# A change to a kernel

A Trainium2 kernel in raw Bass. Each change is traced through the code before it is run; then its result is given, and at the end why.

## The inputs

From the reference program:

~~~python
D_MODEL = 1024
BATCH = 1
SEQ = 256
DEPTH = 2
GRID_W = 64
CTX_LEN = 256
FNET_GROUPS = 4
FNET_GROUP_DIM = 128
FNET_WIDTH = FNET_GROUPS * FNET_GROUP_DIM
NA_HEADS = 8
NA_HEAD_DIM = 64
NA_WIDTH = NA_HEADS * NA_HEAD_DIM
NA_KH = 8
NA_KW = 16
NA_SCALE = NA_HEAD_DIM ** -0.5
MLA_HEADS = 8
MLA_Q_LORA = 256
MLA_KV_LORA = 128
MLA_NOPE_DIM = 64
MLA_ROPE_DIM = 32
MLA_V_DIM = 64
MLA_WIDTH = MLA_HEADS * MLA_V_DIM
MLA_SCALE = (MLA_NOPE_DIM + MLA_ROPE_DIM) ** -0.5
ATTN_BLOCK = 128
ROPE_BASE = 10000.0
N_BRANCH = 3
BRANCH_DIM = 512
FFN_HIDDEN = -(-8 * D_MODEL // (3 * 256)) * 256
NORM_EPS = 1e-5
DEEPNORM_ALPHA = (2 * DEPTH) ** 0.25
DEEPNORM_BETA = (8 * DEPTH) ** -0.25
IN_SIZES = (FNET_WIDTH, NA_WIDTH, NA_WIDTH, NA_WIDTH, MLA_Q_LORA, MLA_KV_LORA, MLA_ROPE_DIM, N_BRANCH * D_MODEL)
IN_DIM = int(sum(IN_SIZES))
IN_OFFSETS = [int(v) for v in np.cumsum(IN_SIZES)[:-1]]
N_MIXERS = 2
N_LAYERS_A = (DEPTH + N_MIXERS - 1) // N_MIXERS
LRU_WIDTH = D_MODEL
def setup_inputs(seed=0):
    out = dict(first_inputs(seed))
    for name, value in second_inputs(seed + 1).items():
        if name != "x":
            out[name + "_2"] = value
    return out
def setup_inputs(seed=0):
    import zlib
    import numpy as np
    out = dict(_drawn_inputs(seed))
    spreads = {}
    factors = {'c_ctx': 3.597,
     'b_mod': 3.173,
     'mla_q_norm_g': 8.0,
     'mla_kv_norm_g': 8.0,
     'w_qr': 4.685,
     'na_rpb': 8.0,
     'norm_mix_g_2': 3.459,
     'lru_b_y_2': 8.0,
     'lru_b_in_2': 6.433,
     'lru_conv_b_2': 5.9,
     'lru_b_a_2': 8.0,
     'lru_b_x_2': 8.0,
     'lru_b_out_2': 22.759,
     'norm_ffn_g_2': 3.703,
     'pool_scale_2': 4.201}
    for name, (base, spread) in spreads.items():
        noise = np.random.default_rng([zlib.crc32(name.encode()), seed]).standard_normal(out[name].shape)
        drawn = base * np.exp(spread * noise) if base else spread * noise
        out[name] = jnp.asarray(drawn.astype(out[name].dtype))
    for name, factor in factors.items():
        out[name] = (out[name] * factor).astype(out[name].dtype)
    return out
~~~

## The kernel

This version passes the check below. Parts that the changes do not touch are left out, as marked.

~~~python
from contextlib import ExitStack
import numpy as np
import concourse.bass as bass
from concourse import mybir
F32 = mybir.dt.float32
F32R = mybir.dt.float32r
ALU = mybir.AluOpType
ACT = mybir.ActivationFunctionType
AX = mybir.AxisListType
P = 128
D = 1024
KT = D // P
SEQ = 256
CTX = 256
TOK = SEQ + CTX
GRID_W = 64
HEADS = 8
KW = 16
NA_SCALE = 64 ** -0.5
MLA_SCALE = 96 ** -0.5
LN_EPS = 1e-5
# ... lines 22 to 25 left out
RPB_RUN = 5 * 31 + GRID_W
# ... lines 27 to 71 left out
        rows = slice(half * P, half * P + P)
        at = C_DFT + 256 + half * SEQ
# ... lines 74 to 76 left out
        behind = n[None, :] - n[:, None]
# ... lines 78 to 88 left out
class Counts:
    def __init__(self, eng, sems, own, dry=False):
        self.eng, self.sems, self.names, self.dry = eng, sems, own, dry
        self.start = {n: 0 for n in sems}
        self.count = {n: 0 for n in own}
        self.turn, self.stride = None, {}
        self.bank = {}
# ... lines 96 to 103 left out
    def at(self, name, further=0):
        return self.value(name, self.start[name] + further)
    def own(self, name):
        return self.value(name, self.count[name])
    def up(self, name, by=1):
        assert name in self.names, name
# ... lines 110 to 125 stand in the diff
           "spread_done", "values_half", "gate_filled"],
    "pool": ["pool_done", "gated_done", "square_added"],
}
def build(nc, A, out, const):
    stack = ExitStack()
    offset = [16512]
# ... lines 132 to 139 left out
        return nc.alloc_sbuf_tensor_at(name, list(shape), dt, offset=at)
    X = sb("X", [P, KT, TOK])
    def pair(name, rows):
        n = rows * TOK
        both = sb(name, [P, 2 * n + 64], F32R)
        def at(shift):
            return [both[:, j * n + shift:(j + 1) * n + shift].rearrange("p (k t) -> p k t", k=rows) for j in range(2)]
# ... lines 147 to 149 left out
    SH = sb("SH", [P, 4, KT, P], F32R)
    SL = sb("SL", [P, 4, KT, P], F32R)
    RAW = [sb(f"RAW{p}", [P, KT, 2 * P]) for p in range(2)]
    SIDE = sb("SIDE", [P, KT, 512])
    YH_AT, YB, *Y_IN = pair("YB", 4)
# ... lines 155 to 160 stand in the diff
    MODROW = sb("MODROW", [P, 512])
    DER = sb("DER", [P, 12, KT])
    SM = sb("SM", [P, 16])
    SIDESUM = sb("SIDESUM", [P, 16])
    REG = offset[0]
    def reg(name, at, shape, dt=F32):
        return sb(name, shape, dt, at=REG + 4 * at)
# ... lines 168 to 170 left out
    VROW = [MACC[:, j:j + 2, :].rearrange("p a b -> p (a b)").rearrange("p (a b) -> p a b", b=SEQ) for j in (4, 6, 0)]
    XROW = [X[:, 0:4, SEQ:TOK], None, X[:, 4:8, SEQ:TOK]]
    NQ = reg("NQ", 0, [P, 4, TOK])
# ... lines 174 to 191 left out
    GATE = reg("GATE", 11264, [P, 4, TOK])
# ... lines 193 to 196 left out
    S1 = reg("S1", 10240, [P, TOK])
# ... lines 198 to 202 left out
    NT = reg("NT", 0, [P, 2, TOK])
# ... lines 204 to 218 left out
    sem = {n: stack.enter_context(nc.semaphore(n)) for names in OWN.values() for n in names}
# ... lines 220 to 255 left out
        def __init__(self, mat, chunk, per_turn=0):
            self.mat, self.chunk, self.per_turn = mat, chunk, per_turn
        def at(self, K):
            return self.chunk if not self.per_turn or K.turn is None else K.turn * self.per_turn + self.chunk
# ... lines 260 to 269 left out
                e.wait_ge(sem["dve_read"], K.at("dve_read"))
# ... lines 271 to 276 left out
        def act(self, e, K, m):
            pass
# ... lines 279 to 308 left out
    class RowSums:
        flip_at = 2
        behind_gate = False
        def __init__(self, *spans, parts=None, late=False):
            self.spans = spans
            self.pieces = [(mat, first + j, vs) for mat, first, n, vs in spans for j in range(n)]
            self.halves = len(self.pieces) // 2
            self.rows = XROW if late else VROW
            self.parts = parts or {1: {0: (0,), 2: (1,)}, 2: {-1: (0,), 0: (1,), 1: (2,), 2: (3,)},
                                   3: {-1: (0, 1), 0: (2, 3), 1: (4,), 2: (5,)},
                                   4: {-1: (0, 1), 0: (2, 3), 1: (4, 5), 2: (6, 7)}}[self.halves]
        def slot(self, K, i):
            return (K.start["side_read"] + i) % 2
        def load(self, e, K, i, signal):
            mat, first, _ = self.pieces[2 * i]
# ... lines 324 to 326 left out
            src = wmod_t[mat].rearrange("(n p) k -> p n k", p=P)
            e.dma_start(SIDE[:, 4 * slot:4 * slot + 4, :].rearrange("p (n a) b -> p n (a b)", n=2), src[:, first:first + 2, :]) \
                .then_inc(K.up(f"{signal}{slot}_loaded", 16), 16)
        def sp(self, e, K, j):
            if K.s("side_rows"):
                e.wait_ge(sem["side_rows"], K.at("side_rows"))
            if K.s("qkv_done"):
                e.wait_ge(sem["qkv_done"], K.at("qkv_done"))
            if K.s("values_done"):
                e.wait_ge(sem["values_done"], K.at("values_done"))
            for i in range(min(2, self.halves)):
                self.load(e, K, i, "half")
        def act(self, e, K, m):
            if m + 2 < self.halves:
                self.load(e, K, m + 2, "later")
        def sums(self, e, K, m):
            for j in self.parts.get(m, ()):
                i, a = j // 2, j % 2
                slot = self.slot(K, i)
                if a == 0:
                    if i == 0:
# ... lines 348 to 354 stand in the diff
                for n, v in enumerate(vs):
                    last = n == len(vs) - 1
# ... lines 357 to 366 left out
        def dve(self, e, K, j):
            e.wait_ge(sem["side_read"], K.own("side_read"))
            at = 0
            for mat, first, n, vs in self.spans:
# ... lines 371 to 377 stand in the diff
    class Unit:
# ... lines 379 to 381 left out
        kt = KT
# ... lines 383 to 387 left out
        tokens = (0, TOK)
        nxt = None
# ... lines 390 to 395 stand in the diff
                     by_k=False, late=0, rows_at=0):
            self.w, self.cols, self.rhs_count, self.side, self.dst, self.scale = w, cols, rhs_count, side, dst, scale
            self.layer, self.col, self.h0, self.krow, self.per_turn, self.tile0 = layer, col, h0, krow, per_turn, tile0
# ... lines 399 to 410 left out
        def sp(self, e, K):
            if not self.loaded:
                self.load(e, K)
            if self.side:
                self.side.sp(e, K, 0)
# ... lines 416 to 433 stand in the diff
                early = self.kt - (3 if self.tokens == (0, SEQ) else 2)
                steps = [(m, k) for k in range(early) for m in range(4)]
                return steps + [(m, k) for m in range(4) for k in range(early, self.kt)]
            first = 2 if self.late else 0
# ... lines 438 to 441 left out
        def pe(self, e, K):
            waited = -1
            for m, k in self.order():
# ... lines 445 to 455 left out
                if k == 0:
                    e.wait_ge(sem["weight_low"], K.at("weight_low", m - 3))
# ... lines 458 to 485 left out
        def act(self, e, K):
            for m in range(4):
                if self.mid and m == 2:
# ... lines 489 to 498 stand in the diff
            for m in range(4):
# ... lines 500 to 507 left out
                if m == 3 and self.side:
# ... lines 509 to 516 stand in the diff
            pass
        def read_dve(self, e, K, m):
            pass
    class Columns(Unit):
        def src(self, K, p):
            c = self.cols[p]
            if self.per_turn and K.turn is not None:
                return rows(self.w)[:, self.krow:self.krow + self.kt, bass.ds(K.turn * self.per_turn + c, 256)]
            return rows(self.w)[:, self.krow:self.krow + self.kt, c:c + 256]
# ... lines 526 to 597 left out
    class Values(Columns):
# ... lines 599 to 609 left out
                        e.wait_ge(sem["weight_low"], K.at("weight_low", m1 - 4))
# ... lines 611 to 635 left out
        def read_act(self, e, K, m):
            e.activation(NV[:, m, :], PS[m][:, :], ACT.Copy).then_inc(K.up("act_read"), 1)
    class Branch(Columns):
        rows_tile = 2
        kt = 4
        read = "dddd"
        opened = None
        def read_dve(self, e, K, m):
# ... lines 644 to 646 left out
            if self.opened:
                gate = self.opened(m)[:, c0:c1]
                e.wait_ge(sem["gate_open"], K.at("gate_open", m - 3))
            else:
                gate = GATE[:, m, c0:c1]
                e.wait_ge(sem["act_read"], K.at("act_read", -4 + m + 1))
            if self.b == 0:
                e.tensor_tensor(acc, ps, gate, ALU.mult).then_inc(K.up("dve_read"), 1)
                return
            tmp = HT[:, m % 2, c0:c1]
            e.tensor_tensor(tmp, ps, gate, ALU.mult).then_inc(K.up("dve_read"), 1)
            e.wait_ge(sem["dve_read"], K.own("dve_read"))
            e.tensor_tensor(acc, acc, tmp, ALU.add).then_inc(K.up("dve_done"), 1)
            e.wait_ge(sem["dve_done"], K.own("dve_done"))
            if self.b == 2:
                high, low = H_IN[self.layer]
                e.tensor_copy(high[:, i, c0:c1], acc).then_inc(K.up("dve_done"), 1)
                e.wait_ge(sem["dve_done"], K.own("dve_done"))
                e.tensor_tensor(low[:, i, c0:c1], acc, high[:, i, c0:c1].bitcast(F32), ALU.subtract) \
# ... lines 666 to 689 stand in the diff
        def read_dve(self, e, K, m):
            i = self.tile0 + m
            c0, c1 = self.tokens
            if self.folded and m == 0:
                e.wait_ge(sem["pool_done"], K.at("pool_done"))
            for s, c in enumerate(range(c0, c1, SEQ)):
# ... lines 696 to 705 stand in the diff
        def read_act(self, e, K, m):
            t = self.tile0 + m - 1
            if not self.stats or t < 0:
                return
            c0, c1 = self.tokens
            e.wait_ge(sem["dve_read"], K.at("dve_read", m))
# ... lines 712 to 716 left out
            e.activation(to, X[:, t, c0:c1], ACT.Square).then_inc(K.up("tile_squared"), 1)
    class UpGated(Columns):
        read = "aadd"
        def src(self, K, p):
            w = rows(A["w_ffn_gate" if p == 0 else "w_ffn_up"][self.layer])
            if self.per_turn and K.turn is not None:
                return w[:, :, bass.ds(K.turn * self.per_turn + self.col, 256)]
            return w[:, :, self.col:self.col + 256]
        def read_act(self, e, K, m):
            if m < 2:
                c0, c1 = self.tokens
                e.wait_ge(sem["dve_read"], K.at("dve_read", m - 1))
                e.activation(SG[:, m, c0:c1], PS[m][:, 0:c1 - c0], ACT.Silu).then_inc(K.up("act_read"), 1)
# ... lines 730 to 736 left out
            e.tensor_tensor(HT[:, j, c0:c1], PS[m][:, 0:c1 - c0], SG[:, j, c0:c1], ALU.mult).then_inc(K.up("dve_read"), 1)
            e.wait_ge(sem["dve_read"], K.own("dve_read"))
# ... lines 739 to 743 left out
            e.wait_ge(sem["hidden_low"], K.own("hidden_low"))
    class UpSquared(Columns):
        read = "dddd"
        tokens = (0, SEQ)
# ... lines 748 to 755 left out
            e.wait_ge(sem["dve_read"], K.own("dve_read"))
# ... lines 757 to 759 left out
            e.tensor_tensor(low[:, h, 0:SEQ], ht, high[:, h, 0:SEQ].bitcast(F32), ALU.subtract).then_inc(K.up("hidden_low"), 1)
# ... lines 761 to 763 left out
        stats = False
        ready = ("hidden_low", True)
        def src(self, K, p):
            w, c = rows(self.w), self.cols[p]
            if self.per_turn and K.turn is not None:
                return w[:, bass.ds(K.turn * self.per_turn + self.krow, self.kt), c:c + 256]
            return w[:, self.krow:self.krow + self.kt, c:c + 256]
    class Norm:
        opening = None
        def __init__(self, tokens=(0, TOK), mean=True, write_x=True, to="a", eps=LN_EPS, stats=False, prep=None,
                     g=None, b=None, sc=None, sh=None, split=False,
                     summed=False, paired=False, home=1):
            self.tokens, self.mean, self.write_x, self.to, self.eps = tokens, mean, write_x, to, eps
            self.stats = stats
            self.summed, self.paired, self.home = summed, paired, home
            self.prep, self.g, self.b, self.sc, self.sh = prep, g, b, sc, sh
            self.split = split
        def sp(self, e, K):
            pass
# ... lines 783 to 804 left out
                        .then_inc(K.up("squares_added"), 1)
        def pe_sums(self, e, K):
# ... lines 807 to 813 stand in the diff
            e.wait_ge(sem[reader], K.value(reader, count))
            n = c1 - c0
            if self.mean:
# ... lines 817 to 822 left out
                ins = self.add_columns(e, 6, 0, SQR[:, 1, n:2 * n], False, True)
            else:
# ... lines 825 to 831 stand in the diff
            ins.then_inc(K.up("sums_done"), 1)
        def pe_spread(self, e, K):
# ... lines 834 to 866 left out
                e.tensor_scalar(var, var, 0.0, self.eps, ALU.max, ALU.add).then_inc(K.up("var_done"), 1)
                self.diagonals(e, K, MU, mu)
            else:
                e.tensor_scalar(var, squares, 1.0 / D, self.eps, ALU.mult, ALU.add).then_inc(K.up("var_done"), 1)
# ... lines 871 to 913 left out
        def centre(self, e, K, k):
# ... lines 915 to 924 left out
            else:
# ... lines 926 to 934 stand in the diff
            e.activation(var, var, ACT.Sqrt).then_inc(K.up("root_done"), 1)
        def act(self, e, K):
# ... lines 937 to 939 left out
            for k in range(KT):
                e.wait_ge(sem["centred"], K.at("centred", k - 1 if self.split else k + 1))
# ... lines 942 to 956 left out
                if self.stats:
# ... lines 958 to 960 left out
                    e.activation(A32[:, k % 2, c0:c1], X[:, k, c0:c1], ACT.Square).then_inc(K.up("normed_squared"), 1)
# ... lines 962 to 965 left out
    class Load:
        def sp(self, e, K):
            pass
        pe = dve = pool = sp
    class LoadTransform(Load):
        def act(self, e, K):
            if K.s("hidden_low"):
                e.wait_ge(sem["hidden_low"], K.at("hidden_low"))
# ... lines 974 to 993 stand in the diff
        def act(self, e, K):
            e.wait_ge(sem["input_low"], K.at("input_low"))
            flat = A["na_rpb"].rearrange("l h a b -> (l h a b)")
            for r in range(2):
                first = flat.offset + self.layer * 3720 + 464 - (10 - r) * 31 - 15 - 63
                src = bass.AP(flat.tensor, first, [[1, GRID_W], [465, HEADS], [1, RPB_RUN]])
                e.dma_start(RPB[64 * r:64 * r + 64, :, :], src).then_inc(K.up("rpb_loaded", 16), 16)
    class LoadLatentWeights(Load):
        def __init__(self, layer):
            self.layer = layer
        def act(self, e, K):
            e.wait_ge(sem["side_rows"], K.at("side_rows"))
            e.wait_ge(sem["side_read"], K.at("side_read"))
            w_uq, w_qr = (A[n][self.layer].rearrange("(k p) (h c) -> p k h c", p=P, h=HEADS) for n in ("w_uq", "w_qr"))
            for k in range(2):
                e.dma_start(W96[:, k, :, 0:64], w_uq[:, k]).then_inc(K.up("latent_w_loaded", 16), 16)
                e.dma_start(W96[:, k, :, 64:96], w_qr[:, k]).then_inc(K.up("latent_w_loaded", 16), 16)
            e.dma_start(WUK, A["w_uk"][self.layer]).then_inc(K.up("latent_w_loaded", 16), 16)
            e.dma_start(WUV, A["w_uv"][self.layer]).then_inc(K.up("latent_w_loaded", 16), 16)
# ... lines 1013 to 1018 stand in the diff
        def __init__(self, streams):
            self.streams = streams
            self.high, self.low = Y_IN[2 - streams]
        def sp(self, e, K):
            pass
        pool = sp
        def pe(self, e, K):
# ... lines 1026 to 1030 left out
            for s in range(self.streams):
                for tt in range(2):
                    for gp in range(2):
                        b = 2 * tt + gp
                        if s:
                            e.wait_ge(sem["branch_low"], K.at("branch_low", 2 * (s - 1) + 2))
# ... lines 1037 to 1081 left out
        def sp(self, e, K):
            pass
# ... lines 1084 to 1095 left out
        def __init__(self, streams, home, **kw):
            super().__init__(**kw)
            self.streams, self.home = streams, home
            done, self.ends = 0, []
            for turn, n in enumerate(self.STEPS[streams]):
                done += n
                if n and done % KT == 0:
                    self.ends.append(turn)
# ... lines 1104 to 1107 left out
                e.wait_ge(sem["weight_low"], K.at("weight_low", m - 3))
# ... lines 1109 to 1127 left out
        def __init__(self, unit, to):
            self.unit, self.to = unit, to
        def act(self, e, K):
            e.wait_ge(sem["gate_copied"], K.own("gate_copied"))
            for m in range(4):
                e.activation(self.to(m), self.unit.home(m), ACT.Sigmoid).then_inc(K.up("gate_open"), 1)
# ... lines 1134 to 1136 left out
        def __init__(self, kind, streams, gate):
            self.kind, self.gate = kind, gate
            self.high, self.low = Y_IN[2 - streams]
            self.steps = [(s, 2 * hp + j, qt) for s in range(streams) for hp in range(HEADS // 2) for qt in range(2)
                          for j in range(2)]
            self.pairs = len(self.steps) // 4
            self.probs = PR3 if kind == "na" else PR
            self.depth = 3 if kind == "na" else 2
        def sp(self, e, K):
            self.gate.sp(e, K)
# ... lines 1147 to 1168 left out
                e.wait_ge(sem["keys_copied"], K.at("keys_copied"))
# ... lines 1170 to 1185 left out
                e.wait_ge(sem["probs_ready"], K.at("probs_ready", n + 1))
# ... lines 1187 to 1199 left out
                    e.wait_ge(sem["branch_low"], K.at("branch_low", pair))
# ... lines 1201 to 1250 left out
                e.wait_ge(sem["max_done"], K.at("max_done", n + 1))
# ... lines 1252 to 1297 left out
                    e.tensor_reduce(limit, ps, AX.X, ALU.max, negate=True).then_inc(K.up("max_done"), 1)
# ... lines 1299 to 1306 left out
                    e.tensor_reduce(limit, ps, AX.X, ALU.min).then_inc(K.up("max_done"), 1)
# ... lines 1308 to 1314 left out
                e.tensor_scalar(pr, pr, rinv, None, ALU.mult).then_inc(K.up("probs_ready"), 1)
# ... lines 1316 to 1340 left out
        def __init__(self, nq):
            self.nq = nq
        def act(self, e, K):
            nq = self.nq
            e.wait_ge(sem["act_read"], K.own("act_read"))
            for t in range(2):
                e.activation(SQ3[:, t, 0:nq], CQ[:, t, 0:nq], ACT.Square).then_inc(K.up("latent_squared"), 1)
            e.activation(SQ3[:, 2, :], CKV[:, :], ACT.Square).then_inc(K.up("latent_squared"), 1)
    class LatentNorm:
        def __init__(self, layer, nq):
            self.layer, self.nq = layer, nq
# ... lines 1352 to 1364 left out
        def act(self, e, K):
            nq = self.nq
            e.activation(SM[:, 8:9], ONES[:, 0:1], ACT.Sqrt).then_inc(K.up("act_done"), 1)
            e.wait_ge(sem["var_done"], K.at("var_done", 1))
            e.activation(RT[:, 0, 0:nq], RT[:, 0, 0:nq], ACT.Sqrt).then_inc(K.up("root_done"), 1)
            e.activation(RT[:, 1, :], RT[:, 1, :], ACT.Sqrt).then_inc(K.up("root_done"), 1)
# ... lines 1371 to 1375 left out
            e.tensor_scalar(RT[:, 1, :], PS[7][:, :], 1.0 / 128, LN_EPS, ALU.mult, ALU.add).then_inc(K.up("var_done"), 1)
# ... lines 1377 to 1396 left out
        def __init__(self, layer, nq):
            self.layer, self.nq = layer, nq
        def sp(self, e, K):
            pass
# ... lines 1401 to 1425 left out
                    e.wait_ge(sem["keys_copied"], K.at("keys_copied", h - 1))
# ... lines 1427 to 1464 left out
                e.tensor_copy(K96[0:64, h, :], PS[5 + 2 * (h % 2)][0:64, :]).then_inc(K.up("keys_copied"), 1)
# ... lines 1466 to 1473 left out
        def __init__(self, unit, norm):
            self.unit, self.norm = unit, norm
            unit.loaded = True
            unit.opening = norm.opening = self
            unit.side.rows_ahead, unit.side.turns_ahead = 2, 2
# ... lines 1479 to 1490 left out
            e.wait_ge(sem["vectors_loaded"], K.at("vectors_loaded", 16))
# ... lines 1492 to 1526 left out
            e.wait_ge(sem["vectors_loaded"], K.at("vectors_loaded", 16))
# ... lines 1528 to 1601 left out
            e.wait_ge(sem["tokens1_loaded"], 16)
# ... lines 1603 to 1617 left out
        def act(self, e, K):
            high_out(e, K, 0)
            super().act(e, K)
# ... lines 1621 to 1641 left out
        def sp(self, e, K):
            pass
        pe = pool = sp
        def act(self, e, K):
            high_out(e, K, 1)
# ... lines 1647 to 1650 left out
        def sp(self, e, K):
            pass
# ... lines 1653 to 1657 left out
            e.wait_ge(sem["pool_done"], K.own("pool_done"))
# ... lines 1659 to 1685 left out
            e.tensor_tensor(Y8L[:, i, :], xc, Y8H[:, i, :].bitcast(F32), ALU.subtract).then_inc(K.up("hidden_low"), 1)
    class Gates(Columns):
        def src(self, K, p):
            w = A["lru_w_a_2" if p == 0 else "lru_w_x_2"][0]
            return w.rearrange("b (k p) n -> p (b k) n", p=P)
# ... lines 1691 to 1695 left out
                        e.wait_ge(sem["weight_low"], K.at("weight_low", 2 * p + c - 3))
# ... lines 1697 to 1704 left out
                            e.wait_ge(sem["hidden_low"], K.at("hidden_low", j + 1 - KT))
# ... lines 1706 to 1730 left out
    class PoolMix(Residual):
        kt = 4
        tokens = (0, SEQ)
        def src(self, K, p):
            return self.w[2 * p:2 * p + 2].rearrange("g (k p) n -> p (g k) n", p=P)
# ... lines 1736 to 1742 left out
                e.wait_ge(sem["weight_low"], K.at("weight_low", 2 * p - 2))
# ... lines 1744 to 1790 left out
        def read_dve(self, e, K, m):
            for j in range(2):
                i = 2 * m + j
                e.scalar_tensor_tensor(out=X[:, i, 0:SEQ], in0=PS[m][:, 256 * j:256 * j + 256], scalar=self.scale(0, i),
                                       in1=X[:, i, 0:SEQ], op0=ALU.mult, op1=ALU.add) \
                    .then_inc(K.up("dve_read" if j else "dve_done"), 1)
        def read_act(self, e, K, m):
            to = S2[:, :] if m == 0 else SQR[:, m % 2, :]
            e.wait_ge(sem["dve_read"], K.at("dve_read", m + 1))
# ... lines 1800 to 1805 left out
        def pool(self, e, K):
            for m in range(1, 3):
                e.wait_ge(sem["tile_squared"], K.at("tile_squared", m + 1))
                if m > 1:
# ... lines 1810 to 1815 stand in the diff
                Final.gain(e, K, k)
    class Final:
# ... lines 1818 to 1823 left out
        def pe(self, e, K):
# ... lines 1825 to 1837 left out
            e.wait_ge(sem["last_squared"], K.at("last_squared", 1))
# ... lines 1839 to 1845 left out
            e.wait_ge(sem["dve_read"], K.at("dve_read"))
# ... lines 1847 to 1849 left out
            e.wait_ge(sem["var_done"], K.at("var_done", 1))
            e.activation(SM[:, 0:2], SM[:, 0:2], ACT.Sqrt).then_inc(K.up("root_done"), 1)
            e.wait_ge(sem["var_done"], K.at("var_done", 2))
# ... lines 1853 to 1862 left out
            e.wait_ge(sem["var_done"], K.own("var_done"))
# ... lines 1864 to 1867 left out
        def sp(self, e, K):
            for t in range(2):
                e.wait_ge(sem["copied_out"], K.at("copied_out", t + 1))
                e.wait_ge(sem["act_done"], K.at("act_done", t + 2))
                e.dma_start(out[0].rearrange("(t p) d -> p t d", p=P)[:, t, :], OUTS[:, t, :]) \
                    .then_inc(K.up("out_done", 16), 16)
            e.wait_ge(sem["out_done"], K.at("out_done", 32))
    class LruConst:
        def sp(self, e, K):
            pass
# ... lines 1878 to 1901 left out
        def act(self, e, K):
            e.wait_ge(sem["lambda_done"], K.at("lambda_done", 1))
            e.activation(DER[:, 8, :], DER[:, 8, :], ACT.Exp, scale=-1.0).then_inc(K.up("silu_done"), 1)
# ... lines 1905 to 1932 left out
    def prep_gain(mat, chunk, streams):
        def f(e, K):
            e.wait_ge(sem["side_added"], K.own("side_added"))
            for s in range(streams):
                e.tensor_scalar(DER[:, 4 + s, :], mod(mat, chunk, s), 1.0, None, ALU.add).then_inc(K.up("dve_done"), 1)
                e.wait_ge(sem["dve_done"], K.own("dve_done"))
        return f
    def prep_rms(gname, row, mat, chunk_sc):
        def f(e, K):
            e.wait_ge(sem["side_added"], K.own("side_added"))
            e.scalar_tensor_tensor(out=DER[:, 2, :], in0=mod(mat, chunk_sc, 2), scalar=1.0,
                                   in1=vec(gname, row, 8), op0=ALU.add, op1=ALU.mult).then_inc(K.up("dve_done"), 1)
# ... lines 1945 to 1950 left out
    seq = []
# ... lines 1952 to 1955 left out
        return RowSums(whole(mat, chunk, 0, 1), **kw)
    def two(mat, chunk):
# ... lines 1958 to 1964 stand in the diff
         "down 0": RowSums((1, 0, 2, (0, 1))), "down 1": RowSums((1, 2, 2, (0, 1))),
# ... lines 1966 to 1974 stand in the diff
         "up 1 0": halves(3, 11, 1), "up 1 1": halves(3, 12, 1), "up 1 2": halves(3, 13, 1), "up 1 3": halves(3, 14, 1)},
        {"recurrent out 1": halves(3, 15, 1), "down 0 0 0": halves(3, 16, 1), "down 0 0 1": halves(3, 17, 1),
         "down 0 1 0": halves(3, 18, 1), "down 0 1 1": halves(3, 19, 1), "down 0 2 0": halves(3, 20, 1),
         "down 0 2 1": halves(3, 21, 1), "down 0 3 0": halves(3, 22, 1), "up 1 0 0": halves(3, 23, 1)},
    ]
    def up_gated(l, tokens, col, h0, side, by_k=False):
        return UpGated(by_k=by_k, rhs=A_IN[l], layer=l, tokens=tokens, col=col, h0=h0, side=side, ready=("input_low", True))
    for l in range(2):
# ... lines 1983 to 1986 left out
        if l == 0:
            norm = Norm(tokens=tok, g=lambda k: DER[:, 0, k:k + 1], b=lambda k: DER[:, 1, k:k + 1], split=True, home=0,
                        sc=lambda s, k: DER[:, 2 + s, k:k + 1], sh=lambda s, k: DER[:, 8 + s, k:k + 1])
        first = Copied(rows_at=6 if l == 0 else 0, w=wi[l], rhs=A_IN[l], cols=(512, 768), tokens=tok, side=side("queries"), scale=-NA_SCALE,
# ... lines 1991 to 1998 stand in the diff
        seq.append(Features(w=wi[l], rhs=A_IN[l], cols=(0, 256), tokens=tok, side=side("features"), dst=lambda m, N=N: FT[:, m, 0:N]))
        seq.append(Values(w=wi[l], rhs=A_IN[l], cols=(1536, 1792), side=side("values")))
# ... lines 2001 to 2003 left out
        def gate(b, half):
# ... lines 2005 to 2011 left out
        if l == 0:
            raw = opened = [lambda m: SIDE[:, 4 + m, :]] * 2
        else:
            raw = [lambda m: NQ[:, m, SEQ:TOK], lambda m: Q96[:, m, SEQ:TOK]]
# ... lines 2016 to 2018 left out
        seq.append(Compressed(w=wi[l], rhs=A_IN[l], cols=(2048, 2304), offs=(0, P, 0, 64), tokens=tok, side=side('compressed'),
                              dst=lambda m, N=N: (CQ[:, 0, 0:N], CQ[:, 1, 0:N], CKV[:, :], KR[:, :])[m]))
# ... lines 2021 to 2034 left out
                                ready=("hidden_low", True), late=4 if half == 0 else 0, side=side(f"out {half}"), tile0=4 * half, first=half == 0,
# ... lines 2036 to 2040 left out
        seq.append(Norm(tokens=tok, home=l, g=lambda k: DER[:, 0, k:k + 1], b=lambda k: DER[:, 1, k:k + 1],
                        sc=lambda s, k: DER[:, 2 + s, k:k + 1], sh=lambda s, k: DER[:, 8 + s, k:k + 1],
                        prep=prep_ln("ln1_g", "ln1_b", 8 * l, ALPHA, l, 3, streams)))
# ... lines 2044 to 2049 left out
        if l == 0:
            seq.insert(-2, SiluRows((0, 1, 2)))
        seq += [down(16, 6, half, side(f"down {half}"), False) for half in range(2)]
# ... lines 2053 to 2058 stand in the diff
                        to=None if final else "a", stats=final,
                        prep=prep_ln("ln2_g", "ln2_b", 8 * l, 1.0 if final else ALPHA, None if final else 1, 0, 2)))
# ... lines 2061 to 2063 left out
        return Norm(tokens=lat, mean=False, write_x=False, eps=RMS_EPS, sc=lambda s, k: DER[:, 2, k:k + 1],
                    sh=lambda s, k: mod(mat, chunk, 2, k), prep=prep_rms(gname, row, mat, chunk + 1), **kw)
    def mlp(layer):
        w1, w2 = A["ffn_w1_2"][layer], A["ffn_w2_2"][layer]
        for t in range(4):
# ... lines 2069 to 2071 left out
            seq.extend((LastDown if last and layer == 1 and half else Down)(
                rhs=H_IN[1], w=w2, cols=(half * 512, half * 512 + 256), tokens=lat, krow=base, kt=8, tile0=4 * half,
                side=side(f"down {layer} {t} {half}"), first=half == 0, stats=last, mean=False, rhs_count=8,
                late=0 if half else 4, scale=lambda s, i: mod(2 + layer, 5, 2, i)) for half in range(2))
    seq.append(LoadWindows())
    seq.append(rms("norm_mix_g_2", 0, 2, 0, summed=True))
    conv = [Conv(rhs=A_IN[1], w=A["lru_w_in_2"][0], cols=(half * 512, half * 512 + 256), tokens=lat, tile0=4 * half,
                 ready=("input_low", True), by_k=half == 0) for half in range(2)]
# ... lines 2080 to 2085 stand in the diff
                     late=0 if half else 4, scale=lambda s, i: mod(2, 2, 2, i)) for half in range(2)]
    seq.append(rms("norm_ffn_g_2", 0, 2, 3))
    mlp(0)
    seq.append(rms("norm_mix_g_2", 8, 3, 0))
    seq.append(PoolMix(w=A["pool_w_2"][0], tokens=lat, mean=False, prep=prep_pool, scale=lambda s, i: DER[:, 3, i:i + 1]))
# ... lines 2091 to 2132 left out
        K = Counts(eng, sems, OWN[engine])
# ... lines 2134 to 2178 left out
    tokens = np.concatenate([np.asarray(inputs["x"])[0], np.asarray(inputs["ctx"])[0]])
# ... lines 2180 to 2186 left out
    first = {"tokens": np.ascontiguousarray(tokens.T.reshape(KT, P, TOK).transpose(1, 0, 2)).reshape(P, KT * TOK),
             "vectors": columns}
# ... lines 2189 to 2210 left out
~~~

## The check

Each version is built for the chip and then run in the instruction-level simulator with its race detector on. The run must end, and the outputs must be finite and agree with the reference within bounds. A version can fail by a data race, a semaphore race, a deadlock, NaN or inf, wrong values, a read of memory that it has not written, or a refusal by the build. The simulator fills memory that was never written with NaN and refuses most reads of bytes that still belong to an earlier tile. The race detector takes semaphore waits and drains, with what follows from them, as order. Queue order serves between TensorE's matmuls and transposes, except in the row-tile case below; on another engine it does not order a compute instruction's write after an earlier compute instruction's read, whatever the distance. It also counts as data races, when nothing orders them, two engines on one PSUM bank and 32-partition quadrant, reads included; two matmuls from different row tiles of one tiling mode into one bank and quadrant; and two Pool instructions in which different Q7 cores both read or both write the same 16 partitions, the cores being counted from each operand's start partition. A wait on an engine's compute instruction covers its earlier compute instructions. Most reads of SBUF or PSUM bytes last written under another tensor's name are refused, padding included.

## Change 1, to the kernel above

~~~diff
--- before.py
+++ after.py
@@ -110,16 +110,16 @@
         self.count[name] += by
         return self.sems[name]
 OWN = {
-    "sp": ["pair0_loaded", "pair1_loaded", "tokens0_loaded", "tokens1_loaded", "vectors_loaded", "chunk0_loaded", "chunk1_loaded",
+    "sp": ["pair0_loaded", "pair1_loaded", "spare0_loaded", "spare1_loaded", "tokens0_loaded", "tokens1_loaded", "vectors_loaded", "chunk0_loaded", "chunk1_loaded",
            "chunk2_loaded", "chunk3_loaded", "side_loaded", "half0_loaded",
-           "half1_loaded", "out_done"],
+           "half1_loaded", "rows_loaded", "out_done"],
     "act": ["weight_high", "act_read", "act_done", "x_normed", "modulated", "root_done",
             "exp_done", "turned_copied", "branch_high", "features_copied", "queries_copied", "constants_loaded",
             "rpb_loaded", "latent_w_loaded", "latent_squared", "silu_done", "last_squared", "normed_squared", "decay_done",
             "tap_done", "tile_squared", "out_high", "gate_copied", "gate_open",
-            "rows_loaded", "rows_ready", "later0_loaded", "later1_loaded"],
+            "late_rows_loaded", "rows_ready", "later0_loaded", "later1_loaded"],
     "dve": ["weight_low", "dve_read", "side_read", "side_flipped", "side_added", "dve_done", "centred", "input_low", "one_minus_a2", "scanned",
-            "max_done", "probs_ready", "branch_low", "keys_copied", "hidden_low", "var_done",
+            "totalled", "max_done", "probs_ready", "branch_low", "keys_copied", "hidden_low", "var_done",
             "rotary_copied", "rotated_done", "lambda_done", "diagonals", "half_ready", "gated_out", "bias_done", "latent_normed", "copied_out"],
     "pe": ["products", "squares_added", "side_rows", "side_turned", "sums_done", "scores_done", "probs_turned",
            "values_done", "features_done", "tokens_done", "squares_summed", "qkv_done", "rotary_done", "x_turned",
@@ -155,6 +155,7 @@
     MACC = sb("MACC", [P, KT, TOK])
     VEC = sb("VEC", [P, 4, P])
     MODT = sb("MODT", [P, 4, 48, 3])
+    RAWS = [RAW, [MACC[:, 4 * p:4 * p + 4, :].rearrange("p a b -> p (a b)").rearrange("p (k c) -> p k c", c=2 * P) for p in range(2)]]
     CC = sb("CC", [P, KT, 32])
     CON = sb("CON", [P, C_KEEP])
     ONES = sb("ONES", [P, P])
@@ -348,7 +349,7 @@
                         e.wait_ge(sem["rows_ready"], K.at("rows_ready"))
                         e.wait_ge(sem["side_added"], K.own("side_added"))
                     signal = f"{'half' if i < 2 else 'later'}{slot}_loaded"
-                    e.wait_ge(sem[signal], K.at(signal, 16))
+                    e.wait_ge(sem[signal], K.at(signal, 16 * max(1, i // 2)))
                 vs = self.pieces[j][2]
                 row = SIDE[:, 4 * slot + 2 * a:4 * slot + 2 * a + 2, :].rearrange("p a b -> p (a b)") \
                     .rearrange("p (a b) -> p a b", b=SEQ)
@@ -371,7 +372,8 @@
                 name, row = bmod[mat]
                 t, r = place[name]
                 bias = VEC[:, t, r + row + first:r + row + first + n]
-                sums = SIDESUM[:, :].rearrange("p (v c) -> p c v", v=2)[:, at:at + n, 0:len(vs)]
+                sums = SIDESUM[:, at:at + n].unsqueeze(2) if len(vs) == 1 else \
+                    SIDESUM[:, :].rearrange("p (v c) -> p c v", v=2)[:, at:at + n, :]
                 e.tensor_tensor(MODT[:, mat, first:first + n, vs[0]:vs[-1] + 1], sums,
                                 bias.unsqueeze(2).to_broadcast([P, n, len(vs)]), ALU.add).then_inc(K.up("side_added"), 1)
                 at += n
@@ -390,6 +392,7 @@
         loaded = False
         ready = None
         hold = False
+        raw, pair, behind, over_branch, alone = RAW, "pair", 6, False, False
         def __init__(self, w=None, cols=None, tokens=None, offs=None, rhs=None, rhs_count=KT, side=None, ready=None,
                      dst=None, func=None, scale=1.0, layer=0, col=0, h0=0, krow=0, kt=None, per_turn=0, tile0=0, b=0,
                      half=0, u=0, first=True, stats=None, mean=True, folded=False, prep=None,
@@ -416,18 +419,20 @@
         def load(self, e, K):
             for p in range(2):
                 if K.s("products"):
-                    e.wait_ge(sem["weight_low"], K.at("weight_low", 2 * p - 6))
-                e.dma_start(RAW[p][:, 0:self.kt, :], self.src(K, p)).then_inc(K.up(f"pair{p}_loaded", 16), 16)
+                    e.wait_ge(sem["weight_low"], K.at("weight_low", 2 * p - self.behind))
+                if self.over_branch:
+                    e.wait_ge(sem["hidden_low"], K.at("hidden_low"))
+                e.dma_start(self.raw[p][:, 0:self.kt, :], self.src(K, p)).then_inc(K.up(f"{self.pair}{p}_loaded", 16), 16)
         def split_act(self, e, K, m, loads):
             p = m // 2
-            e.wait_ge(sem[f"pair{p}_loaded"], K.at(f"pair{p}_loaded", 16 * loads))
+            e.wait_ge(sem[f"{self.pair}{p}_loaded"], K.at(f"{self.pair}{p}_loaded", 16 if self.alone else 16 * loads))
             kt, o = self.kt, self.offs[m]
-            e.activation(SH[:, m, 0:kt, :], RAW[p][:, 0:kt, o:o + P], ACT.Copy).then_inc(K.up("weight_high"), 1)
+            e.activation(SH[:, m, 0:kt, :], self.raw[p][:, 0:kt, o:o + P], ACT.Copy).then_inc(K.up("weight_high"), 1)
         def split_dve(self, e, K, m, before=0):
             p = m // 2
             e.wait_ge(sem["weight_high"], K.at("weight_high", m + 1 - before))
             kt, o = self.kt, self.offs[m]
-            e.tensor_tensor(SL[:, m, 0:kt, :], RAW[p][:, 0:kt, o:o + P], SH[:, m, 0:kt, :].bitcast(F32),
+            e.tensor_tensor(SL[:, m, 0:kt, :], self.raw[p][:, 0:kt, o:o + P], SH[:, m, 0:kt, :].bitcast(F32),
                             ALU.subtract).then_inc(K.up("weight_low"), 1)
         def order(self):
             if self.by_k:
@@ -489,10 +494,14 @@
                     self.mid.act(e, K)
                 e.wait_ge(sem["products"], K.at("products", self.freed(m)))
                 self.read_act(e, K, m)
+                if m == 3:
+                    self.last_square(e, K)
                 if self.nxt:
                     self.nxt.split_act(e, K, m, 1 if self.loaded else 2)
                 if self.side:
                     self.side.act(e, K, m)
+        def last_square(self, e, K):
+            pass
         def dve(self, e, K):
             if self.side:
                 self.side.sums(e, K, -1)
@@ -509,8 +518,11 @@
                     self.side.dve(e, K, 0)
                 if self.nxt:
                     self.nxt.split_dve(e, K, m)
+                self.total(e, K, m)
                 if self.side:
                     self.side.sums(e, K, m)
+        def total(self, e, K, m):
+            pass
         def pool(self, e, K):
             pass
         def read_act(self, e, K, m):
@@ -666,24 +678,13 @@
                     .then_inc(K.up("hidden_low"), 1)
     def stats_pool(e, K, first, tokens, mean):
         c0, c1 = tokens
-        def total(t):
-            e.wait_ge(sem["dve_read"], K.at("dve_read", t % 4 + 1))
-            so_far = X[:, 0, c0:c1]
-            if t > 1:
-                e.wait_ge(sem["pool_done"], K.own("pool_done"))
-                so_far = S1[:, c0:c1]
-            e.tensor_tensor(S1[:, c0:c1], so_far, X[:, t, c0:c1], ALU.add).then_inc(K.up("pool_done"), 1)
         def add_square(t):
             e.wait_ge(sem["tile_squared"], K.at("tile_squared", t + 1 if first else t - 2))
             if t > 1:
                 e.wait_ge(sem["square_added"], K.own("square_added"))
             e.tensor_tensor(S2[:, c0:c1], S2[:, c0:c1], SQR[:, t % 2, c0:c1], ALU.add).then_inc(K.up("square_added"), 1)
         for t in range(1, 3) if first else range(3, KT - 1 if mean else KT - 2):
-            if mean and t != 3:
-                total(t)
             add_square(t)
-        if mean and first:
-            total(3)
     class Residual(Columns):
         read = "dddd"
         stats = True
@@ -696,10 +697,24 @@
                 ins = e.scalar_tensor_tensor(out=X[:, i, c:c + SEQ], in0=PS[m][:, c:c + SEQ], scalar=self.scale(s, i),
                                              in1=X[:, i, c:c + SEQ], op0=ALU.mult, op1=ALU.add)
                 ins.then_inc(K.up("dve_read" if c + SEQ == c1 else "dve_done"), 1)
+        def last_square(self, e, K):
+            if self.stats and not self.first:
+                c0, c1 = self.tokens
+                e.wait_ge(sem["dve_read"], K.at("dve_read", 4))
+                e.activation(NT[:, 1, c0:c1], X[:, KT - 1, c0:c1], ACT.Square).then_inc(K.up("last_squared"), 1)
         def dve(self, e, K):
             if self.prep:
                 self.prep(e, K)
             super().dve(e, K)
+        def total(self, e, K, m):
+            t = self.tile0 + m
+            if self.stats and self.mean and 0 < t < KT - 1:
+                c0, c1 = self.tokens
+                e.wait_ge(sem["dve_read"], K.own("dve_read"))
+                if t > 1:
+                    e.wait_ge(sem["totalled"], K.own("totalled"))
+                e.tensor_tensor(S1[:, c0:c1], S1[:, c0:c1] if t > 1 else X[:, 0, c0:c1], X[:, t, c0:c1], ALU.add) \
+                    .then_inc(K.up("totalled"), 1)
         def pool(self, e, K):
             if self.stats:
                 stats_pool(e, K, self.first, self.tokens, self.mean)
@@ -807,7 +822,8 @@
             c0, c1 = self.tokens
             if K.s("square_added"):
                 e.wait_ge(sem["square_added"], K.at("square_added"))
-                e.wait_ge(sem["pool_done"], K.at("pool_done"))
+                if self.mean:
+                    e.wait_ge(sem["totalled"], K.at("totalled"))
             else:
                 e.wait_ge(sem["dve_done"], K.at("dve_done"))
             reader, count = K.bank[6]
@@ -825,7 +841,7 @@
                 if not self.mean:
                     e.wait_ge(sem["tile_squared"], K.at("tile_squared"))
                     self.add_columns(e, 6, 0, SQR[:, 0, c0:c1], False, False)
-                e.wait_ge(sem["last_squared"], K.at("last_squared", 1))
+                e.wait_ge(sem["last_squared"], K.at("last_squared"))
                 if self.mean:
                     self.add_columns(e, 6, 4, X[:, KT - 1, c0:c1], False, False)
                 ins = self.add_columns(e, 6, 0, NT[:, 1, c0:c1], False, True)
@@ -926,9 +942,6 @@
                 e.tensor_tensor(t, X[:, k, c0:c1], self.mean_rstd()[1], ALU.mult).then_inc(K.up("centred"), 1)
         def act_root(self, e, K):
             c0, c1 = self.tokens
-            if not self.split and not self.summed and not self.paired:
-                e.wait_ge(sem["dve_read"], K.at("dve_read"))
-                e.activation(NT[:, 1, c0:c1], X[:, KT - 1, c0:c1], ACT.Square).then_inc(K.up("last_squared"), 1)
             e.activation(SM[:, 8:9], ONES[:, 0:1], ACT.Sqrt).then_inc(K.up("act_done"), 1)
             e.wait_ge(sem["var_done"], K.at("var_done", 1))
             var = SM[:, 0:len(self.blocks())]
@@ -974,20 +987,35 @@
                 e.wait_ge(sem["side_read"], K.at("side_read"))
             e.dma_start(DFT[:, 0:1280], const[:, C_DFT:C_DFT + 1280]).then_inc(K.up("constants_loaded", 16), 16)
     class LoadRows(Load):
-        def __init__(self, vs, late=False):
-            self.vs, self.rows = vs, XROW if late else VROW
-        def act(self, e, K):
+        def __init__(self, vs):
+            self.vs = vs
+        def sp(self, e, K):
             if K.s("hidden_low"):
                 e.wait_ge(sem["hidden_low"], K.at("hidden_low"))
             for v in self.vs:
                 c = A[("c", "c_ctx", "c_2")[v]]
-                e.dma_start(self.rows[v], bass.AP(c.tensor, c.offset, [[0, P], [SEQ, 4], [1, SEQ]])) \
+                e.dma_start(VROW[v], bass.AP(c.tensor, c.offset, [[0, P], [SEQ, 4], [1, SEQ]])) \
                     .then_inc(K.up("rows_loaded", 16), 16)
-    class SiluRows(LoadRows):
+        def act(self, e, K):
+            pass
+    class SiluRows(Load):
+        def __init__(self, vs):
+            self.vs = vs
         def act(self, e, K):
             e.wait_ge(sem["rows_loaded"], K.at("rows_loaded"))
             for v in self.vs:
-                e.activation(self.rows[v], self.rows[v], ACT.Silu).then_inc(K.up("rows_ready"), 1)
+                e.activation(VROW[v], VROW[v], ACT.Silu).then_inc(K.up("rows_ready"), 1)
+    class LoadLateRows(Load):
+        def act(self, e, K):
+            for v in (0, 2):
+                c = A[("c", "c_ctx", "c_2")[v]]
+                e.dma_start(XROW[v], bass.AP(c.tensor, c.offset, [[0, P], [SEQ, 4], [1, SEQ]])) \
+                    .then_inc(K.up("late_rows_loaded", 16), 16)
+    class SiluLateRows(Load):
+        def act(self, e, K):
+            e.wait_ge(sem["late_rows_loaded"], K.at("late_rows_loaded"))
+            for v in (0, 2):
+                e.activation(XROW[v], XROW[v], ACT.Silu).then_inc(K.up("rows_ready"), 1)
     class LoadRpb(Load):
         def __init__(self, layer):
             self.layer = layer
@@ -1013,6 +1041,7 @@
     class LoadWindows(Load):
         def act(self, e, K):
             e.wait_ge(sem["hidden_low"], K.at("hidden_low"))
+            e.wait_ge(sem["weight_low"], K.at("weight_low", -4))
             src = const[:, C_POOL:C_ALL].rearrange("p (g t n) -> p g t n", g=4, t=2)
             e.dma_start(MIX[:, :, :, :], src).then_inc(K.up("constants_loaded", 16), 16)
     class Fourier:
@@ -1810,6 +1839,8 @@
                     e.wait_ge(sem["square_added"], K.own("square_added"))
                 e.tensor_tensor(S2[:, :], S2[:, :], SQR[:, m % 2, :], ALU.add).then_inc(K.up("square_added"), 1)
     class LastDown(Down):
+        def last_square(self, e, K):
+            pass
         def read_act(self, e, K, m):
             super().read_act(e, K, m)
             for k in range(4) if m == 0 else (3 + m,):
@@ -1958,7 +1989,7 @@
         return RowSums(whole(mat, chunk, 2), whole(mat + (chunk + 1) // 12, (chunk + 1) % 12, 2))
     def halves(mat, first, n, parts=None):
         return RowSums((mat, 2 * first, 2 * n, (0,) if mat < 2 else (2,)), parts=parts, late=True)
-    AHEAD = {4: {-1: (0, 1, 2, 3), 0: (4, 5), 1: (6, 7)}, 2: {-1: (0, 1, 2, 3)}}
+    AHEAD = {5: {-1: (0, 1, 2, 3, 4, 5, 6, 7), 0: (8, 9)}, 4: {-1: (0, 1, 2, 3), 0: (4, 5), 1: (6, 7)}, 2: {-1: (0, 1, 2, 3)}}
     SIDES = [
         {"queries": Side(0, 4), "keys": both(0, 5), "features": both(0, 6), "values": both(0, 7, parts=AHEAD[2]),
          "gate 0 0": both(0, 8), "gate 0 1": Side(0, 9), "up 1": both(0, 10), "up 2": both(0, 11),
@@ -1966,9 +1997,9 @@
          "up 0 0": both(1, 1), "up 0 1": both(1, 2), "up 0 2": both(1, 3), "up 0 3": two(2, 0),
          "down 0 0": two(2, 2), "down 0 1": two(2, 4), "up 1 0": two(2, 6), "up 1 1": two(2, 8), "up 1 2": two(2, 10),
          "up 1 3": two(3, 0)},
-        {"keys": halves(1, 8, 3), "values": halves(1, 11, 4, AHEAD[4]), "gate 0 0": halves(1, 15, 1),
-         "gate 0 1": halves(1, 16, 2), "compressed": halves(1, 18, 2, {1: (0, 1), 2: (2, 3)}),
-         "gate 2 0": halves(1, 20, 1, {2: (0, 1)}), "up 0": halves(1, 21, 1), "up 1": halves(1, 22, 1), "up 2": halves(1, 23, 1),
+        {"keys": halves(1, 8, 3), "values": halves(1, 11, 5, AHEAD[5]),
+         "gate 0 1": halves(1, 16, 2), "compressed": halves(1, 18, 4, {0: (0, 1), 1: (2, 3), 2: (4, 5, 6, 7)}),
+         "gate 2 0": halves(1, 22, 1, {2: (0, 1)}), "up 0": halves(1, 23, 1),
          "down 1": halves(3, 4, 1),
          "up 0 0": halves(3, 5, 1), "up 0 1": halves(3, 6, 1), "up 0 2": halves(3, 7, 1), "up 0 3": halves(3, 8, 1),
          "down 0 0": halves(3, 9, 1), "down 0 1": halves(3, 10, 1),
@@ -1991,8 +2022,8 @@
                        ready=("input_low", True), by_k=True, dst=lambda m, N=N: NQ[:, m, 0:N])
         if l == 0:
             seq += [Opening(first, norm), norm]
-        rows_here = ((0, 1), False) if l == 0 else ((0, 2), True)
-        seq += [LoadTransform(), LoadRpb(l), LoadRows(*rows_here), first, SiluRows(*rows_here), Bias()]
+        load, silu = (LoadRows((0, 1)), SiluRows((0, 1))) if l == 0 else (LoadLateRows(), SiluLateRows())
+        seq += [LoadTransform(), LoadRpb(l), load, first, silu, Bias()]
         seq.append(Copied(w=wi[l], rhs=A_IN[l], cols=(1024, 1280), side=side("keys"), dst=lambda m: NK[:, m, :]))
         if l == 1:
             seq.append(LruConst())
@@ -2053,6 +2084,10 @@
         for t in range(2):
             seq += [up_gated(l, tok, 1024 * t + 256 * u, 2 * u, side(f"up {t} {u}")) for u in range(4)]
             seq += [down(8 * t, 8, half, side(f"down {t} {half}"), t == 1) for half in range(2)]
+        if l == 1:
+            for j, unit in enumerate(seq[-17:]):
+                unit.raw, unit.pair = RAWS[(j + 1) % 2], ("pair", "spare")[(j + 1) % 2]
+                unit.behind, unit.over_branch, unit.alone = 10, j == 0, True
         final = l == 1
         seq.append(Norm(tokens=tok, g=lambda k: DER[:, 0, k:k + 1], b=lambda k: DER[:, 1, k:k + 1],
                         sc=lambda s, k: DER[:, 2 + s, k:k + 1], sh=lambda s, k: DER[:, 8 + s, k:k + 1],
@@ -2080,6 +2115,7 @@
     gelu = [kind(rhs=A_IN[1], w=A["lru_w_y_2"][0], cols=(half * 512, half * 512 + 256), tokens=lat, tile0=4 * half)
             for half, kind in enumerate((GeluLru, GeluOut))]
     gelu[1].bank0 = 4
+    conv[0].alone = True
     seq += [LruBias(), conv[0], conv[1], Gates(), gelu[0], gelu[1], LruOut()]
     seq += [Residual(w=A["lru_w_out_2"][0], cols=(half * 512, half * 512 + 256), tokens=lat, tile0=4 * half,
                      first=half == 0, mean=False, folded=half == 0, side=side(f'recurrent out {half}'), rhs=(Y8H, Y8L), ready=("hidden_low", True),
~~~

### Trace

1. The hunks in order.
- `OWN`: `rows_loaded` moves from act to sp. New semaphores are `spare0_loaded` and `spare1_loaded` (sp), `late_rows_loaded` (act) and `totalled` (dve).
- `RAWS`: a second pair of weight buffers laid over `MACC`.
- `sums`: the later-load wait becomes `16 * max(1, i // 2)`.
- `RowSums.dve`: one-vector spans read `SIDESUM[:, at:at + n]`.
- `Unit`: `raw`, `pair`, `behind`, `over_branch`, `alone`, used in `load` and the two splits, plus hooks `last_square` and `total`.
- `stats_pool`: the `S1` totals leave Pool. `Residual.total` does them on VectorE.
- `Residual.last_square`: the square of tile 7 into `NT[:, 1]` leaves `act_root`. PE waits change to match.
- `LoadRows` goes to sp. `LoadLateRows` and `SiluLateRows` serve layer 1.
- `LoadWindows` gains a `weight_low` wait. `LastDown.last_square` is empty.
- `AHEAD[5]` is added and the layer-1 sides are regrouped.
- The last 17 entries of layer 1 alternate buffers, and `conv[0].alone = True`.

2. View shapes. `MACC[:, 4*p:4*p+4, :]` holds 4·512 = 2048 floats, and `(k c)` with c=256 gives k=8. The two halves are disjoint, and the view stays under the name `MACC`, so the DMA writes what ACT and DVE read. No SBUF is added.

3. Which entries does `seq[-17:]` cover? The printed part has two `down {half}` and 2·(4+2)=12 units, making 14. The three before them are `up 0..2`, whose appends are left out. They match `down(16, 6, ...)`: six hidden tiles, two per unit. So j=0 is `up 0`, and no `Norm` falls inside.

4. Do the buffer waits match? At the start of unit u, `weight_low` includes u's own four splits, made in u-1. Splits of u-1 occupy -8..-4 and those of u-2 occupy -12..-8. The old wait `2*p - 6` is m=1 (or 3) of u-1. The new -10 and -8 are m=1 and 3 of u-2.
- j=2 reuses the buffer of j=0, which is u-2.
- j=1 reuses `RAW` after `out 1`, also u-2.
- j=16 has (16+1)%2=1, spare, after j=14.

Each DVE split waits for `weight_high` first, so ACT's read is covered too. This closes.

5. Load counts. In unit j-1, `split_act` for j waits start+16 on j's own pair. Unit j-1 loads the other pair, so only j adds 16 there, and `alone` is right. For j=0, called from `out 1`, spare starts at 0 and the wait is 16. For `conv[0]`, called from j=16 (spare), pair adds only 16, hence `conv[0].alone`. `conv[1]` is called from `conv[0]` on the same pair: 32, as before. Could a later DMA feed an earlier wait? The load of j+2 is issued after the splits of j, which follow that wait. No.

6. Is `MACC` free at j=0? The branch's last read of `acc` is the subtraction that raises `hidden_low`, and `over_branch` waits for the full start value. Those increments precede `out 0`, so they do not need `up 0` loaded; there is no cycle. Layer 1's rows are in `XROW`, inside `X`, so `VROW` is not live.

7. Who writes over `MACC` next? `LoadWindows` now waits `weight_low` at start-4. With `conv[0]` split inside j=16, that is the end of j=16's splits, so every use of spare is over. Where `MIX` lies is left out, but the wait is enough for either place.

8. Five halves in `values`. Slices i=0,1 come from sp. Slices i=2,3,4 come from ACT at m=0,1,2. The `later` slot repeats for i=2 and i=4, with waits 16·1 and 16·2; i=3 uses 16·1 on the other slot. DVE consumes pieces 0..7 at m=-1, before its own m=0. Can ACT reach m=1 without it? ACT m=0 and m=1 need `products` of a unit whose weights were split earlier, and `split_act` needs only the sp load. Pieces 8,9 at DVE m=0 need ACT m=2, again free of this unit's DVE past m=-1. The slot wait inside `load` (324 to 326) is left out, but pieces 0..5 are consumed in order at m=-1, so it can be met.

9. `compressed` has four halves. Pieces 0,1 at DVE m=0 follow `split_dve(0)`, which needs `split_act(0)`. ACT issues that before `side.act(0)` loads i=2. The same holds for m=1 and i=3, and 4..7 at m=2 come after both. Coverage of matrix 1 is 8-10, 11-15, 16-17, 18-21, 22, 23: complete.

10. `SIDESUM` has 16 columns. n=10 would break the old view of 8; the direct slice `0:10` with `unsqueeze(2)` gives [P,10,1], the shape of the destination. The accumulator column is on left-out lines; an 8·n+j form with n=0 gives 0..9.

11. Totals. `total` runs for t=1..6: units with `tile0` 0 give 1,2,3 and `tile0` 4 give 4,5,6. Each waits own `dve_read`, covering both streams of the tile and tile 0, then, for t > 1, own `totalled`. The Trainium skill's VectorE page says a same-engine read-after-write needs a semaphore; both waits are present. PE waits `totalled` at the norm's start before reading `S1`. The old `total(t)` was released by the same `dve_read`, so the write into `S1`'s bytes comes no earlier than before. Non-mean norms never read `S1`.

12. Last square. ACT at m=3 waits `products` for m=3, then `dve_read` start+4. DVE reaches its m=3 read after `split_dve(2)`, which needs only ACT m=2. ACT then does `split_act(3)`, which DVE wants after its read. No cycle. `NT[:, 1]` is written when all the unit's products are done, so PE inputs at region 0 are finished. PE's `K.at("last_squared")` now counts it in the start.
- `out 1`, `down 1 1`, `recurrent out 1` and `mlp(0)`'s last `Down` each give one.
- `PoolMix` has its own `act`, which does not call `last_square`, so it skips.
- `LastDown` passes, and `Final` still counts its own +1.

13. `LoadLateRows` has no `hidden_low` wait. Just before it on ACT, `LoadTransform` waits `hidden_low` and `LoadRpb` waits `input_low`, so the norm's DVE reads of `X` are finished. `SiluLateRows` waits `late_rows_loaded` at its start, which holds both DMAs.

14. `LoadRows` on sp. The first has `hidden_low` 0 and no wait. The second, `(0, 1, 2)`, stands on left-out lines. Does its wait on sp hold up a weight load that `hidden_low` needs? It would if it sat directly between the last branch and `out 0`. After the `out` units it waits on finished branches and delays only `up 0`, which the branches do not need. The position cannot be settled from the printed lines.

15. Weighing. No printed line yields a fault. The riskiest new access is the j=0 DMA into `MACC`, closed by `over_branch`'s `hidden_low` wait, with `behind` = 10 for the rest. The residual doubts are the place of the second `LoadRows` (a hang) and unseen aliases of `MACC`. The forecast is that the version passes.

Verdict before the run: it passes the check (chance of passing: 77 in 100).

### Result

The version passed the check. It also gave the right result on a Trainium2 chip.

## Why change 1 passed

A near version failed with a semaphore race:

~~~text
SemaphoreRace: SP (I-495) increments semaphore 100:pair0_loaded from 880 to 896 and is not ordered after Activation (I-2602)'s wait for it >= 880, which can be met by SP (I-490) (incremented it to 880) and also by this update: on hardware the wait may pass after either.
~~~

From that version to this one:

~~~diff
--- before.py
+++ after.py
@@ -111,5 +111,5 @@
         return self.sems[name]
 OWN = {
-    "sp": ["pair0_loaded", "pair1_loaded", "tokens0_loaded", "tokens1_loaded", "vectors_loaded", "chunk0_loaded", "chunk1_loaded",
+    "sp": ["pair0_loaded", "pair1_loaded", "spare0_loaded", "spare1_loaded", "tokens0_loaded", "tokens1_loaded", "vectors_loaded", "chunk0_loaded", "chunk1_loaded",
            "chunk2_loaded", "chunk3_loaded", "side_loaded", "half0_loaded",
            "half1_loaded", "rows_loaded", "out_done"],
@@ -393,5 +393,5 @@
         ready = None
         hold = False
-        raw, behind, over_branch = RAW, 6, False
+        raw, pair, behind, over_branch, alone = RAW, "pair", 6, False, False
         def __init__(self, w=None, cols=None, tokens=None, offs=None, rhs=None, rhs_count=KT, side=None, ready=None,
                      dst=None, func=None, scale=1.0, layer=0, col=0, h0=0, krow=0, kt=None, per_turn=0, tile0=0, b=0,
@@ -423,8 +423,8 @@
                 if self.over_branch:
                     e.wait_ge(sem["hidden_low"], K.at("hidden_low"))
-                e.dma_start(self.raw[p][:, 0:self.kt, :], self.src(K, p)).then_inc(K.up(f"pair{p}_loaded", 16), 16)
+                e.dma_start(self.raw[p][:, 0:self.kt, :], self.src(K, p)).then_inc(K.up(f"{self.pair}{p}_loaded", 16), 16)
         def split_act(self, e, K, m, loads):
             p = m // 2
-            e.wait_ge(sem[f"pair{p}_loaded"], K.at(f"pair{p}_loaded", 16 * loads))
+            e.wait_ge(sem[f"{self.pair}{p}_loaded"], K.at(f"{self.pair}{p}_loaded", 16 if self.alone else 16 * loads))
             kt, o = self.kt, self.offs[m]
             e.activation(SH[:, m, 0:kt, :], self.raw[p][:, 0:kt, o:o + P], ACT.Copy).then_inc(K.up("weight_high"), 1)
@@ -2087,5 +2087,6 @@
         if l == 1:
             for j, unit in enumerate(seq[-17:]):
-                unit.raw, unit.behind, unit.over_branch = RAWS[(j + 1) % 2], 10, j == 0
+                unit.raw, unit.pair = RAWS[(j + 1) % 2], ("pair", "spare")[(j + 1) % 2]
+                unit.behind, unit.over_branch, unit.alone = 10, j == 0, True
         final = l == 1
         seq.append(Norm(tokens=tok, g=lambda k: DER[:, 0, k:k + 1], b=lambda k: DER[:, 1, k:k + 1],
@@ -2115,4 +2116,5 @@
             for half, kind in enumerate((GeluLru, GeluOut))]
     gelu[1].bank0 = 4
+    conv[0].alone = True
     seq += [LruBias(), conv[0], conv[1], Gates(), gelu[0], gelu[1], LruOut()]
     seq += [Residual(w=A["lru_w_out_2"][0], cols=(half * 512, half * 512 + 256), tokens=lat, tile0=4 * half,
~~~

The place most likely to break is the early weight load. With `behind` = 10, SP issues unit u's pair 0 once `weight_low` shows splits 0 and 1 of unit u-2. That frees the buffer, since `RAW` and the `MACC` views alternate. It does not put the load after ACT's wait for unit u-1's load.

The near version counted both on `pair0_loaded`. ACT's wait for 880 belongs to one load, and the next, unordered with it, raises the semaphore to 896. The message names that race. The units are `out 1` and `up 0`, the first of `seq[-17:]`, because only from there do the loads run two units ahead. The rule comes from the message. The Trainium skill's DMA page gives the chip side: a semaphore shared by two DMAs in flight can pass before the first has landed.

Here `self.pair` alternates "spare" and "pair" with the buffer. The previous load on the same name is u-2's, and its ACT wait precedes the splits that `K.at("weight_low", 2 * p - self.behind)` awaits. The counts follow: one load per name between neighbours, so `alone` waits for start+16. `conv[0]` comes after j=16, which is "spare", so it needs `alone` too. In the earlier kernel the offset of 6 awaited u-1's own splits, which protected the shared name.

The trace in hindsight. The forecast was right. Step 5 decided it: it asked "Could a later DMA feed an earlier wait?" and closed it by the u-2 ordering that step 4 counted. Step 15 ranks the j=0 DMA into `MACC` as riskiest, while the near run points to the semaphore name. Step 3's "three before them are `up 0..2`", step 8's slot wait, step 10's accumulator column and step 14's place of the second `LoadRows` rest on left-out lines. The pass settles for the simulator that this `LoadRows` does not hang and that no alias of `MACC` is hit; the chip result was also right.

To carry over. When a second buffer lets DMA loads run a unit further ahead, check the completion semaphore as well as the buffer: each new load on a name that the consumer's wait for the previous load does not count must be ordered after that wait, or after that previous load's own increment. Then recount the wait offsets at both ends of the alternating stretch.
